# A change to a kernel

A Trainium2 kernel in raw Bass. Each change is traced through the code before it is run; then its result is given, and at the end why.

## The inputs

From the reference program:

~~~python
D_MODEL = 1024
BATCH = 1
SEQ = 512
DEPTH = 2
DEC_BATCH = 8
DEC_SEQ = 8
PAST_LEN = 1024
PAGE_SIZE = 128
HEAD_DIM = 64
SWA_WIDTH = D_MODEL // 2
N_Q_HEADS = SWA_WIDTH // HEAD_DIM
N_KV_HEADS = 2
Q_PER_KV = N_Q_HEADS // N_KV_HEADS
KV_WIDTH = N_KV_HEADS * HEAD_DIM
WINDOW = 128
ROPE_THETA = 500000.0
ROT_DIM = HEAD_DIM // 4
POOL_WINDOWS = (2, 4, 8, 16)
N_POOL_GROUPS = 4
POOL_WIDTH = D_MODEL // 4
POOL_GROUP = POOL_WIDTH // N_POOL_GROUPS
POOL_STATE = max(POOL_WINDOWS) - 1
N_MEM = 256
N_X_HEADS = 4
X_WIDTH = N_X_HEADS * HEAD_DIM
N_BRANCH = 3
IN_COLS = POOL_WIDTH + SWA_WIDTH + 2 * KV_WIDTH + X_WIDTH + N_BRANCH * D_MODEL
SPLITS = (POOL_WIDTH,
          POOL_WIDTH + SWA_WIDTH,
          POOL_WIDTH + SWA_WIDTH + KV_WIDTH,
          POOL_WIDTH + SWA_WIDTH + 2 * KV_WIDTH,
          POOL_WIDTH + SWA_WIDTH + 2 * KV_WIDTH + X_WIDTH)
D_FF = 256 * math.ceil(8 * D_MODEL / 3 / 256)
ALPHA = (2 * DEPTH) ** 0.25
BETA = (8 * DEPTH) ** -0.25
~~~

The reference program's inputs, by name, type and shape:

~~~text
x_prompt: float32 [1, 512, 1024]
x_sample: float32 [8, 8, 1024]
cache_swa_k: float32 [2, 8, 128, 2, 64]
cache_swa_v: float32 [2, 8, 128, 2, 64]
state_pool: float32 [2, 8, 15, 256]
cache_mem_k: float32 [2, 8, 256, 4, 64]
cache_mem_v: float32 [2, 8, 256, 4, 64]
mem_prompt: float32 [1, 256, 1024]
w_mem_k: float32 [2, 1024, 256]
w_mem_v: float32 [2, 1024, 256]
ffn1_w_gate: float32 [2, 1024, 2816]
ffn1_w_up: float32 [2, 1024, 2816]
ffn1_w_down: float32 [2, 2816, 1024]
ln1_g: float32 [2, 1024]
ln1_b: float32 [2, 1024]
w_in: float32 [2, 1024, 4352]
pool_mix: float32 [2, 4, 64, 64]
pool_scale: float32 [2, 256]
attn_sink: float32 [2, 8]
w_br_pool: float32 [2, 256, 1024]
w_br_swa: float32 [2, 512, 1024]
w_br_cross: float32 [2, 256, 1024]
w_o: float32 [2, 1024, 1024]
ln2_g: float32 [2, 1024]
ln2_b: float32 [2, 1024]
ffn2_w_gate: float32 [2, 1024, 2816]
ffn2_w_up: float32 [2, 1024, 2816]
ffn2_w_down: float32 [2, 2816, 1024]
ln3_g: float32 [2, 1024]
ln3_b: float32 [2, 1024]
~~~

## The kernel

This version passes the check below. Parts that the changes do not touch are left out, as marked.

~~~python
from contextlib import ExitStack
import concourse.bass as bass
from concourse import mybir
F32 = mybir.dt.float32
F32R = mybir.dt.float32r
ALU = mybir.AluOpType
ACT = mybir.ActivationFunctionType
AX = mybir.AxisListType
L = 2
P = 128
D = 1024
KC = D // P
# ... lines 13 to 39 left out
SEQ = []
# ... lines 41 to 43 left out
FU = len(SEQ)
PROD = 7 * FU
# ... lines 46 to 48 left out
def place(u, prod, first, late):
    if u == 0 and prod in first:
        return first.index(prod) + 1
    if prod in ("P4", "P3"):
        return 5 + 7 * u + ("P4", "P3").index(prod) + (1 if u + 1 in (FU, late) else 2)
    if prod == "P1":
        return 5 + 7 * (u - 1) + (3 if u == late else 1)
    return 5 + 7 * (u - 1) + 4 + ("P6", "P5", "P7", "P2").index(prod)
FIRST_RUN = ("P1", "P2", "P6", "P5", "P7")
FIRST_FILL = ("P1", "P6", "P5", "P7", "P2")
SLOT = {"P1": 0, "P6": 1, "P5": 2, "P7": 3, "P2": 4, "P4": 5, "P3": 6}
QUARTER = {"P1": 0, "P2": 1, "P4": 3}
SUM = {"P5": 0, "P6": 1, "P7": 2, "P3": 3}
FORM = {"P1": 0, "P2": 1, "P3": 2, "P5": 3, "P7": 4, "P6": 5, "P4": 6}
# ... lines 63 to 91 left out
def build(nc, wblk, wg, wd2, wd3, x0, mem0, cst_d, par_d, mks_d, mvs_d, kcs_d, vcs_d, sps_d,
          y_out, kT_out, v_out, poolp_out, pools_out, mk_out, mv_out, kc_out, vc_out):
    with ExitStack() as ctx:
# ... lines 95 to 120 left out
        hiA, loA = at("hiA", o_wa, [4 * 512], F32R), at("loA", o_wa + 8192, [4 * 512], F32R)
        rawA = at("rawA", o_wa + 16384, [2048])
        hiB, loB = at("hiB", o_wb, [3 * 512], F32R), at("loB", o_wb + 6144, [3 * 512], F32R)
        rawB = at("rawB", o_wb + 12288, [2048])
        sums = at("sums", o_wb + 20480, [4, 512])
        fraw = [rawA, rawB]
        raw = rawA[:, :].rearrange("p (s n) -> p s n", s=2)
        wh = hiA[:, :].rearrange("p (s n) -> p s n", s=2)
        wl = loA[:, :].rearrange("p (s n) -> p s n", s=2)
# ... lines 130 to 165 left out
        S = ctx.enter_context(nc.psum_tensor("S", [P, 2, 512], F32))
# ... lines 167 to 180 left out
        fraw_in = [sem("fraw_in0"), sem("fraw_in1")]
# ... lines 182 to 185 left out
        f_hi, f_lo, f_lo_p, f_sum = sem("f_hi"), sem("f_lo"), sem("f_lo_p"), sem("f_sum")
# ... lines 187 to 219 left out
        def done(fb, u, prod):
            if u < 0:
                return done(fb - 1, FU - 1, prod) if fb else 1
# ... lines 223 to 225 left out
        def lo_count(fb, u, prod):
            return 4 + (fb * FU + u) * 4 + ("P6", "P5", "P7", "P3").index(prod) + 1
        def lo_p_count(fb, u, prod):
            return 6 + (fb * FU + u) * 3 + ("P1", "P2", "P4").index(prod) + 1
        def unit_count(fb, u):
            return 2 + fb * FU + u + 1
# ... lines 232 to 237 left out
        def slot(parts, prod, n):
            s = SLOT[prod]
            return parts[s // 4][:, (s % 4) * 512:(s % 4) * 512 + n]
        def quarter(u, prod, n):
            return fraw[u % 2][:, QUARTER[prod] * n:QUARTER[prod] * n + n]
# ... lines 243 to 266 left out
                    return t[:, 0:1, :].rearrange("p a (b k) -> p a b k", b=2)
                return t[:, 0:512].rearrange("p (a b k) -> p a b k", a=1, b=2)
            if t is S:
                return t[:, :, :].rearrange("p a (b k) -> p a b k", b=2)
            return t[:, :].rearrange("p (a b k) -> p a b k", a=2, b=2)
        def out_parts(i):
            g = GROUPS[i]
            o = TP[:, 0, :]
            if g[0] == "swa":
                a = g[2] * HD
                return [(lambda y: y[a:a + HD, 2:6, g[1] * WIN:(g[1] + 1) * WIN],
                         o[a:a + HD, :].rearrange("p (g t) -> p g t", g=4))]
            if g[0] == "cross":
                return [(lambda y: y[:, 6:8, g[1] * WIN:(g[1] + 1) * WIN],
                         o[:, 0:256].rearrange("p (c t) -> p c t", c=2))]
            if g[0] == "swa_sample":
                return [(lambda y, kv=kv, gg=gg: y[kv * HD:(kv + 1) * HD, 2 + gg, T_PROMPT:T].rearrange("p (b t) -> p b t", b=8),
                         o.rearrange("p (b kv g t) -> p b kv g t", b=8, kv=2, g=4)[kv * HD:(kv + 1) * HD, :, kv, gg, :])
                        for kv in range(2) for gg in range(4)]
            return [(lambda y, c=c, h=h: y[h * HD:(h + 1) * HD, 6 + c, T_PROMPT:T].rearrange("p (b t) -> p b t", b=8),
                     o.rearrange("p (c b h t) -> p c b h t", c=2, b=8, h=4)[h * HD:(h + 1) * HD, c, :, 2 * c + h, :])
                    for c in range(2) for h in range(2)]
        def first_key(group):
            return WIN if group[0] == "swa" and group[1] == 0 else 0
        @block.sync
        def _(sp):
            def load_pair(qq):
                for s in range(2):
                    b = qq * 2 + s
                    if b >= 2:
                        sp.wait_ge(w_lo, b - 1)
                    sp.dma_start(raw[:, s, :], wblk[b]).then_inc(raw_in[s], 16)
            def load_unit(l, f, u):
                fb = l * 2 + f
# ... lines 301 to 306 stand in the diff
                    sp.wait_ge(blk_done, 2 * pq(l, Q_WO))
                unit = SEQ[u]
                if unit[0] == "G":
                    src = wg[fb * FC + unit[1]]
                elif unit[1] == 0:
                    src = wd2[fb * 4 + unit[2]]
                else:
                    src = wd3[fb * 12 + (unit[1] - 1) * 4 + unit[2]]
                sp.dma_start(fraw[u % 2][:, 0:4 * P * pairs_of(unit)], src).then_inc(fraw_in[u % 2], 16)
            for s in range(2):
                sp.dma_start(mem[:, 4 * s:4 * s + 4, :], mem0[:, 4 * s:4 * s + 4, :]).then_inc(mem_in[s], 16)
                sp.dma_start(raw[:, s, :], wblk[s]).then_inc(raw_in[s], 16)
            load_pair(1)
            sp.dma_start(x[:, :, :], x0).then_inc(x_in, 16)
            load_pair(2)
            sp.dma_start(cst[:, :], cst_d).then_inc(cst_in, 16)
            load_pair(3)
            load_unit(0, 0, 1)
            load_unit(0, 0, 0)
            sp.dma_start(par[:, :], par_d[0]).then_inc(par_in, 16)
            sp.wait_ge(pair_free[1], PAIR_MEM + 1)
            sp.wait_ge(pair_free[0], PAIR_MEM + 1)
            for l in range(L):
                sp.dma_start(mk_out[l], mtmp[:, l, 0:2 * N_MEM]).then_inc(mem_out, 16)
                sp.dma_start(mv_out[l], mtmp[:, l, 2 * N_MEM:]).then_inc(mem_out, 16)
            for l in range(L):
                for u in range(2, FU):
                    load_unit(l, 0, u)
                    if u == 6 and l > 0:
                        sp.wait_ge(xf_full, xf_full_count(l - 1, 2, 1, KC - 1))
                        sp.dma_start(par[:, :], par_d[l]).then_inc(par_in, 16)
                    if u == 8:
                        src = kcs_d[l].rearrange("p (b k) -> p b k", b=DEC_B)[:, :, DEC_T:WIN]
                        sp.dma_start(kc_out[l], src).then_inc(stored, 16)
                        sp.dma_start(vc_out[l], vcs_d[l, DEC_T:WIN, :]).then_inc(stored, 16)
                sp.wait_ge(f_done, done(2 * l, SEQ.index(("G", FC - 1)), "P3"))
                sp.dma_start(kcs[:, :, :].rearrange("p b k -> p (b k)"), kcs_d[l]).then_inc(caches_in, 16)
                sp.dma_start(vcs[:, :, :].rearrange("p b k -> p (b k)"), vcs_d[l]).then_inc(caches_in, 16)
                sp.dma_start(mcs[:, :, :].rearrange("p c k -> p (c k)"), mks_d[l]).then_inc(caches_in, 16)
                with nc.allow_non_contiguous_dma(reason="15 columns per sequence"):
# ... lines 347 to 352 stand in the diff
                sp.wait_ge(blk_done, pq(l, 0) * 2 + 2)
                sp.dma_start(mk[:, :, :].rearrange("p c k -> p (c k)"), mk_out[l]).then_inc(memkv_in, 16)
                sp.dma_start(mv[:, :, :].rearrange("p c k -> p (c k)"), mv_out[l]).then_inc(memkv_in, 16)
                for i in range(2, 6):
                    load_pair(pq(l, i))
                sp.wait_ge(scores_done, l * NG + 2)
                sp.dma_start(mcs[:, :, :].rearrange("p c k -> p (c k)"), mvs_d[l]).then_inc(values_in, 16)
                for i in range(6, 10):
                    load_pair(pq(l, i))
                sp.wait_ge(rope_done, l * 5 + 5)
                sp.dma_start(kT_out[l], k[:, 3 * WIN:T]).then_inc(stored, 16)
                sp.wait_ge(t_free, t_count(l, "v") + 2)
                sp.dma_start(v_out[l, 0:P], v[:, 3, :]).then_inc(stored, 16)
                sp.dma_start(v_out[l, P:P + 64], v[0:64, 4, :]).then_inc(stored, 16)
                sp.wait_ge(pair_free[0], n_use(l, Q_IN + 4) + 2)
                sp.wait_ge(pair_free[1], n_use(l, Q_IN + 4) + 2)
                sp.wait_ge(state_in, l * 32 + 32)
                with nc.allow_non_contiguous_dma(reason="15 columns per sequence"):
                    for c in range(2):
                        sp.dma_start(poolp_out[l, :, c, :], xpp[:, c, T_PROMPT:XP_P]).then_inc(stored, 16)
                        sp.dma_start(pools_out[l, :, c, :, :], xps[:, c, :, DEC_T:XP_S]).then_inc(stored, 16)
                for i in range(10, PAIRS):
                    load_pair(pq(l, i))
                for u in range(FU):
                    load_unit(l, 1, u)
                if l + 1 < L:
                    load_unit(l + 1, 0, 0)
                    load_unit(l + 1, 0, 1)
            for h in range(2):
                sp.wait_ge(xf_full, xf_full_count(L - 1, 2, h, KC - 1))
                sp.dma_start(y_out[:, :, half(h)], x[:, :, half(h)]).then_inc(final_out, 16)
            sp.wait_ge(final_out, 32)
            sp.wait_ge(stored, (2 + 7) * L * 16)
        @block.scalar
        def _(act):
            act.sem_inc(pair_free[0], 1)
            act.sem_inc(pair_free[1], 1)
            act.sem_inc(s_free, 1)
            act.sem_inc(t_free, 1)
# ... lines 392 to 396 left out
            def fill(fb, u, prod):
# ... lines 398 to 402 left out
                elif fb:
                    act.wait_ge(f_done, done(fb - 1, FU - 1, prod))
                if prod in SUM:
                    act.wait_ge(f_sum, (fb * FU + u) * 4 + SUM[prod] + 1)
                    src = sums[:, SUM[prod], 0:n]
                else:
                    act.wait_ge(fraw_in[u % 2], (fb * (FU // 2) + u // 2 + 1) * 16)
                    src = quarter(u, prod, n)
                nc.scalar.activation(slot((hiA, hiB), prod, n), src, ACT.Copy).then_inc(f_hi, 1)
# ... lines 412 to 439 left out
            def ffn(l, f):
                fb = l * 2 + f
                prime(ACT.Silu)
                for u in range(FU + 1):
                    g = u < FU and SEQ[u][0] == "G"
                    old = 0 < u and SEQ[u - 1][0] == "G"
                    odd = old and SEQ[u - 1][1] % 2
                    def fill_next(prod):
                        if u + 1 < FU:
                            fill(fb, u + 1, prod)
                    def fill_rest():
                        if u < FU:
                            fill(fb, u, "P4")
                            fill(fb, u, "P3")
# ... lines 454 to 465 left out
                    if u == TAIL:
# ... lines 467 to 470 left out
                        for prod in ("P1", "P6", "P5", "P7", "P2"):
                            fill_next(prod)
                        continue
                    if g:
                        act.wait_ge(f_done, done(fb, u, "P1"))
                        act.wait_ge(ep_free, unit_count(fb, u - 1))
                        nc.scalar.activation(p1[:, :], al[u % 2], ACT.Copy).then_inc(al_act, 1)
                    fill_next("P1")
                    fill_rest()
                    silu_before()
                    if g:
                        act.wait_ge(f_done, done(fb, u, "P6"))
                        act.wait_ge(de_free, unit_count(fb, u - 1))
                        nc.scalar.activation(u2[:, :], al[u % 2], ACT.Copy).then_inc(al_act, 1)
                    fill_next("P6")
                    round_hidden(0)
                    fill_next("P5")
                    if g:
                        act.wait_ge(f_done, done(fb, u, "P7"))
# ... lines 490 to 492 left out
                    fill_next("P7")
# ... lines 494 to 496 left out
                    fill_next("P2")
            def layer_norm(l, n):
                nxt = 2 * l + n
                prime(ACT.Sqrt)
                for h in range(2):
                    for c in range(KC):
# ... lines 503 to 506 left out
                        if h == 0 and c == 3:
                            if n == 0:
                                act.wait_ge(f_done, done(2 * l, FU - 1, "P7"))
# ... lines 510 to 524 left out
            def norm_plain(l):
                for h in range(2):
                    for c in range(KC):
# ... lines 528 to 530 left out
                        if c in BY_POOL:
                            act.drain()
                            last = nc.scalar.activation(x[:, c, half(h)], x[:, c, half(h)], ACT.Identity, bias=b)
                        last.then_inc(x_hi, 1)
            def norm_forms(l, n):
                fb = 2 * l + n
                for h in range(2):
                    for c in range(KC):
# ... lines 539 to 544 left out
                        act.drain()
# ... lines 546 to 553 left out
            for l in range(L):
# ... lines 555 to 581 left out
                def softmax_exp(i):
# ... lines 583 to 591 left out
                    if kind in ("cross", "cross_sample"):
                        last.then_inc(s_free, 1)
                        act.drain().then_inc(exp_done, 1)
# ... lines 595 to 632 left out
                        gi = i - 2
                        act.wait_ge(blk_done, pq(l, Q_GATES) * 2 + gi + 1)
                        nc.scalar.activation(two(gates[:, gi * T:(gi + 1) * T]), halves(pair[gi % 2]), ACT.Tanh,
                                             scale=0.5).then_inc(pair_free[gi % 2], 1)
                        round_w(pq(l, Q_GATES + 1 + gi // 2), gi % 2)
                    out_hi(i)
                act.wait_ge(stored, (2 + 7) * (l + 1) * 16)
                for i in range(2):
                    for n, (what, mm) in enumerate(MERGE_STEPS):
                        qq = pq(l, Q_MERGE + n // 2) + i * 5
                        act.wait_ge(blk_done, qq * 2 + n % 2 + 1)
                        if what < 3:
                            m_old = i * 2 + (mm - 4)
                            act.wait_ge(merge_sum, l * 8 + i * 4 + (mm - 4) + 1)
                            nc.scalar.activation(two(gates[:, (m_old * 3 + what) * T:(m_old * 3 + what + 1) * T]), halves(pair[n % 2]),
                                                 ACT.Tanh, scale=0.5).then_inc(pair_free[n % 2], 1)
                            round_w(qq + 1, n % 2)
                        else:
                            round_w(qq + 1, n % 2)
                            act.wait_ge(merge_sum, l * 8 + i * 4 + merge_order(mm) + 1)
                            m = i * 2 + mm
                            nc.scalar.activation(mgh[:, m * T:(m + 1) * T], tmp[:, merge_order(mm) % 2, 0:T],
                                                 ACT.Copy).then_inc(merge_hi, 1)
                for i in range(3):
                    for s in range(2):
                        round_w(pq(l, Q_WO) + i + 1, s)
                layer_norm(l, 1)
                norm_forms(l, 1)
                ffn(l, 1)
                layer_norm(l, 2)
                norm_forms(l, 2)
        @block.vector
        def _(dve):
            dve.sem_inc(al_free, 2)
# ... lines 667 to 681 stand in the diff
                                        ALU.subtract).then_inc(xf_lo[0], 1)
            def rest_of_odd(fb, i):
                dve.wait_ge(xf_hi[1], fb * KP + i + 1)
                nc.vector.tensor_tensor(xtl[:, i, 2, :], x[:, 2 * i + 1, TH:T], xth[:, i, 2, :].bitcast(F32),
                                        ALU.subtract).then_inc(xf_lo[1], 1)
            def rest_of_forms(fb, i):
                dve.wait_ge(xf_hi[2], fb * KP + i + 1)
                nc.vector.tensor_tensor(xtl[:, i, 3:7, :], tf[:, i % 2, :, :], xth[:, i, 3:7, :].bitcast(F32),
                                        ALU.subtract).then_inc(xf_lo[2], 1)
            nc.vector.memset(eps[:, :], LN_EPS)
            nc.vector.memset(small[:, 60:62], 1.0).then_inc(small_set, 1)
            for s in range(2):
                cs = slice(4 * s, 4 * s + 4)
                dve.wait_ge(mem_hi, s + 1)
                nc.vector.tensor_tensor(meml[:, cs, :], mem[:, cs, :], memh[:, cs, :].bitcast(F32), ALU.subtract).then_inc(mem_ready, 1)
                rest_w(0, s)
            for i in range(1, PAIR_MEM):
                for s in range(2):
                    rest_w(i, s)
            for i in range(KP):
# ... lines 702 to 709 stand in the diff
                                               op0=ALU.mult, op1=ALU.add).then_inc(pair_free[s], 1)
                dve.drain()
                nc.vector.tensor_tensor(lnsum[:, :], lnsum[:, :], xm, ALU.add)
                dve.drain()
            def ffn(l, f):
                fb = l * 2 + f
                def onto_x(u, m, h, bank, first):
                    xm = x[:, 2 * SEQ[u][2] + m, half(h)]
                    if first and SEQ[u][1] == 0:
                        return nc.vector.scalar_tensor_tensor(out=xm, in0=xm, scalar=ALPHA, in1=bank,
                                                              op0=ALU.mult, op1=ALU.add)
                    dve.drain()
                    return nc.vector.tensor_tensor(xm, xm, bank, ALU.add)
                def into_sum(u, h, m):
                    if SEQ[u][1] != len(PARTS) - 1 or (SEQ[u][2], m) == (0, 0):
                        return
                    a = x[:, 0, half(h)] if SEQ[u][2] == 0 else lnsum[:, half(h)]
                    dve.drain()
                    nc.vector.tensor_tensor(lnsum[:, half(h)], a, x[:, 2 * SEQ[u][2] + m, half(h)], ALU.add)
                for u in range(FU + 1):
                    g = u < FU and SEQ[u][0] == "G"
                    d = u < FU and not g
                    g_old = 0 < u and SEQ[u - 1][0] == "G"
                    d_old = 0 < u and not g_old
                    odd = g_old and SEQ[u - 1][1] % 2
                    r, r_old = u % 2, (u - 1) % 2
                    def p1_of_down():
                        if d:
                            dve.wait_ge(f_done, done(fb, u, "P1"))
                            onto_x(u, 0, 0, al[r], True).then_inc(al_dve, 1)
                    def finish_before():
                        if g_old:
                            dve.wait_ge(f_done, done(fb, u - 1, "P4"))
                            dve.wait_ge(c11_silu, g_count(fb, u - 1))
                            nc.vector.scalar_tensor_tensor(out=hf[:, odd, :], in0=c11[:, :], scalar=0.5, in1=al[r_old],
                                                           op0=ALU.mult, op1=ALU.mult).then_inc(al_free, 1)
                            dve.wait_ge(f_done, done(fb, u - 1, "P3"))
                            nc.vector.tensor_tensor(c12[:, :], u2[:, :], de[r_old], ALU.add).then_inc(de_free, 1)
                        if d_old:
                            dve.wait_ge(f_done, done(fb, u - 1, "P4"))
                            onto_x(u - 1, 1, 0, al[r_old], True).then_inc(al_free, 1)
                            into_sum(u - 1, 0, 0)
                            into_sum(u - 1, 0, 1)
                            dve.wait_ge(f_done, done(fb, u - 1, "P3"))
                            onto_x(u - 1, 0, 1, de[r_old], False).then_inc(de_free, 1)
                            into_sum(u - 1, 1, 0)
                            into_sum(u - 1, 1, 1)
                    def hidden_second():
                        if g_old:
                            dve.wait_ge(c12_silu, g_count(fb, u - 1))
                            last = nc.vector.scalar_tensor_tensor(out=hf[:, 2 if odd else 7, :], in0=c12[:, :], scalar=0.5,
                                                                  in1=c22[:, :], op0=ALU.mult, op1=ALU.mult)
                            if odd:
                                last.then_inc(h_pair, 1)
                    def p6_of_down():
                        if d:
                            dve.wait_ge(f_done, done(fb, u, "P6"))
                            onto_x(u, 0, 1, al[r], True).then_inc(al_dve, 1)
                    def hidden_sums():
                        if odd:
                            dve.drain()
                            nc.vector.tensor_tensor(hf[:, 3, :], hf[:, 7, :], hf[:, 0, :], ALU.subtract)
                            nc.vector.tensor_tensor(hf[:, 4, :], hf[:, 2, :], hf[:, 7, :], ALU.subtract)
                            dve.drain()
                            nc.vector.tensor_tensor(hf[:, 5, :], hf[:, 2, :], hf[:, 3, :], ALU.subtract)
                            dve.drain()
                            nc.vector.tensor_tensor(hf[:, 6, :], hf[:, 1, :], hf[:, 5, :], ALU.subtract).then_inc(h_sums, 1)
                    def rest_of_hidden(group):
                        if odd:
                            n = SEQ[u - 1][1] // 2
                            forms = slice(3 * group, 3 + 4 * group)
                            dve.wait_ge(h_hi, h_count(fb, n, group))
                            nc.vector.tensor_tensor(htl[:, n % 3, forms, :], hf[:, forms, :],
# ... lines 783 to 789 stand in the diff
                            dve.wait_ge(f_done, done(fb, u, "P5"))
                            if g_old and not odd:
                                dve.drain()
                            nc.vector.tensor_tensor(c22[:, :], u3[:, :], de[r], ALU.add).then_inc(de_read, 1)
                        if d:
                            dve.wait_ge(f_done, done(fb, u, "P7"))
                            onto_x(u, 1, 1, al[r], True).then_inc(al_dve, 1)
                            onto_x(u, 1, 1, de[r], False).then_inc(de_read, 1)
                    if u == TAIL:
                        finish_before()
                        hidden_second()
# ... lines 801 to 826 stand in the diff
                        nc.vector.tensor_tensor(c11[:, :], p1[:, :], ep[r], ALU.add).then_inc(ep_free, 1)
# ... lines 828 to 833 stand in the diff
                    nc.vector.tensor_tensor(x[:, c, half(h)], x[:, c, half(h)], TP[:, h, 0:TH], ALU.subtract).then_inc(cent, 1)
            def reciprocal(h):
                nc.vector.reciprocal(lnstd[:, half(h)], lnstd[:, half(h)])
                dve.drain()
            def scale(n, h, c):
                g = par[:, P_LN + 16 * n + c:P_LN + 16 * n + c + 1]
                xc = x[:, c, half(h)]
                nc.vector.scalar_tensor_tensor(out=xc, in0=xc, scalar=g, in1=lnstd[:, half(h)],
                                               op0=ALU.mult, op1=ALU.mult).then_inc(normed, 1)
            def norm_plain(l):
                dve.drain().then_inc(sum_ready, 2)
                center(l, 0, 0)
                rest_w(pq(l, Q_IN), 0)
                center(l, 0, 1)
                dve.drain().then_inc(t_free, 1)
                rest_w(pq(l, Q_IN), 1)
                for h in range(2):
                    if h == 0:
                        dve.wait_ge(std_ready, l * 3 + 1)
                    else:
                        dve.wait_ge(s_free, s_count(l, "var0") + 2)
                    reciprocal(h)
                    for c in range(KC + 1):
                        if c < KC:
                            scale(0, h, c)
                        if c - 1 in BY_DVE:
                            b = par[:, P_LN + 8 + c - 1:P_LN + 8 + c]
                            dve.wait_ge(x_hi, x_hi_count(l, h, c - 1))
                            nc.vector.scalar_tensor_tensor(out=xl[:, c - 1, half(h)], in0=x[:, c - 1, half(h)], scalar=b,
                                                           in1=xh[:, c - 1, half(h)].bitcast(F32), op0=ALU.add,
                                                           op1=ALU.subtract).then_inc(x_lo, 1)
            def norm_forms(l, n):
                fb = 2 * l + n
                forms = fb < 2 * L
                if n == 1:
                    tail = [(6, 0), (7, 1)]
                    def residual(h):
                        for m, s in tail:
                            xm = x[:, m, half(h)]
                            last = nc.vector.scalar_tensor_tensor(out=xm, in0=xm, scalar=ALPHA, in1=pair[s][:, h, 0:TH],
                                                                  op0=ALU.mult, op1=ALU.add)
                            if h == 1:
                                last.then_inc(pair_free[s], 1)
                            dve.drain()
                            nc.vector.tensor_tensor(lnsum[:, half(h)], lnsum[:, half(h)], xm, ALU.add)
                        dve.drain().then_inc(sum_ready, 1)
                    dve.wait_ge(half_done, l + 1)
                    residual(0)
                    center(l, n, 0)
                    dve.wait_ge(blk_done, 2 * pq(l, PAIRS))
                    residual(1)
                    center(l, n, 1)
                else:
                    dve.drain().then_inc(sum_ready, 2)
                    center(l, n, 0)
# ... lines 889 to 896 stand in the diff
                    scale(n, 0, c)
                    if forms and c % 2 and c > 1:
                        rest_of_even(fb, c // 2 - 1)
                dve.wait_ge(s_free, s_count(l, f"var{n}") + 2)
                reciprocal(1)
                for c in range(KC):
                    scale(n, 1, c)
                    if forms and c % 2:
                        if c == 1:
                            rest_of_even(fb, KP - 1)
                        else:
                            rest_of_odd(fb, c // 2 - 1)
                        if c > 3:
                            rest_of_forms(fb, c // 2 - 2)
                if forms:
                    rest_of_odd(fb, KP - 1)
                    rest_of_forms(fb, KP - 2)
                    rest_of_forms(fb, KP - 1)
            for l in range(L):
                ffn(l, 0)
                dve.wait_ge(par_in, l * 16 + 16)
                norm_plain(l)
                nc.vector.tensor_scalar(par[:, P_SCALE:P_SCALE + 2], par[:, P_SCALE:P_SCALE + 2], 0.5, None, ALU.mult)
                nc.vector.tensor_scalar(small[:, 32:41], par[:, P_SINK:P_SINK + 9], -1.0, None, ALU.mult)
                nc.vector.memset(xpp[:, :, 0:POOL_STATE], 0.0)
                nc.vector.memset(qbd, 0.0)
                nc.vector.memset(xbd, 0.0)
                def rope(i):
                    dst = q[:, i, :] if i < 4 else k[:, :]
                    dve.drain()
                    dve.wait_ge(rot_done, l * 5 + i + 1)
                    nc.vector.tensor_tensor(dst, tmp[:, i % 2, 0:T], cst[:, C_COS:C_COS + T], ALU.mult)
                    nc.vector.tensor_tensor(two(prob[0][:, 0:T]), two(cst[:, C_SIN:C_SIN + T]), halves(S), ALU.mult).then_inc(s_free, 1)
                    dve.drain()
# ... lines 931 to 951 left out
                def softmax_max(i):
# ... lines 953 to 969 left out
                    if masked:
                        dve.drain()
# ... lines 972 to 975 left out
                    if masked:
                        dve.drain()
                        if kind == "swa":
                            kv = GROUPS[i][2]
                            nc.vector.tensor_tensor(small[:, 0:4], small[:, 0:4], small[:, 32 + 4 * kv:36 + 4 * kv], ALU.min)
                            dve.drain()
                            last = nc.vector.tensor_tensor(small[:, 4:8], small[:, 0:4],
                                                           par[:, P_SINK + 4 * kv:P_SINK + 4 * kv + 4], ALU.add)
                        else:
                            nc.vector.tensor_scalar(small[:, 0:4], small[:, 0:4], small[:, 40:41], None, ALU.min)
                            dve.drain()
                            last = nc.vector.tensor_scalar(small[:, 4:8], small[:, 0:4], par[:, P_SROW:P_SROW + 1], None, ALU.add)
                    last.then_inc(max_ready, 1)
                def softmax_div(i):
# ... lines 990 to 993 left out
                    if kind in ("swa", "swa_sample"):
                        nc.vector.tensor_tensor(small[:, 8:12], small[:, 8:12], small[:, 16:20], ALU.add)
                        dve.drain()
                    nc.vector.reciprocal(small[:, 20:20 + nj], small[:, 8:8 + nj])
                    dve.drain()
# ... lines 999 to 1005 left out
                def out_lo(i):
                    dve.wait_ge(y_hi, y_before(i) + 1)
                    for dst, src in out_parts(i):
                        last = nc.vector.tensor_tensor(dst(yl), src, dst(yh).bitcast(F32), ALU.subtract)
                    last.then_inc(t_free, 1)
                def pool_lo(c):
                    dve.wait_ge(y_hi, l * (NG + 2) + 4 + 2 * c + 1)
                    nc.vector.scalar_tensor_tensor(out=two(yl[:, c, :]), in0=halves(S), scalar=par[:, P_SCALE + c:P_SCALE + c + 1],
                                                   in1=two(yh[:, c, :]).bitcast(F32), op0=ALU.mult, op1=ALU.subtract).then_inc(s_free, 1)
# ... lines 1015 to 1026 left out
                for i in range(2):
                    for n, (what, mm) in enumerate(MERGE_STEPS):
                        qq = pq(l, Q_MERGE + n // 2) + i * 5
                        rest_w(qq + 1, n % 2)
                        if what == 3:
                            o = merge_order(mm)
                            m = i * 2 + mm
                            gslot = (i * 2 + mm % 4) * 3
                            acc = tmp[:, o % 2, 0:T]
                            dve.wait_ge(blk_done, qq * 2 + n % 2 + 1)
                            if mm >= 4:
                                for s in range(2):
                                    n_gate = max(k for k in range(s, n, 2) if MERGE_STEPS[k][1] == mm)
                                    dve.wait_ge(pair_free[s], n_use(l, Q_MERGE + n_gate // 2) + i * 5 + 2)
                            part = (acc, tmp[:, 2, 0:T], tmp[:, 3, 0:T])
                            sources = [(2, pair[n % 2], pair_free[n % 2]), (0, S, s_free), (1, TP, t_free)]
                            if n == len(MERGE_STEPS) - 1:
                                sources[0:2] = sources[1::-1]
                            for (b, ps, freed), out in zip(sources, part):
                                g = gates[:, (gslot + b) * T:(gslot + b + 1) * T]
                                nc.vector.scalar_tensor_tensor(out=two(out), in0=two(g), scalar=1.0, in1=halves(ps),
                                                               op0=ALU.add, op1=ALU.mult).then_inc(freed, 1)
                            dve.drain()
                            nc.vector.tensor_tensor(acc, acc, part[1], ALU.add)
                            dve.drain()
                            nc.vector.tensor_tensor(acc, acc, part[2], ALU.add).then_inc(merge_sum, 1)
                            dve.wait_ge(merge_hi, l * 8 + i * 4 + o + 1)
                            mt = slice(m * T, (m + 1) * T)
                            nc.vector.tensor_tensor(mgl[:, mt], acc, mgh[:, mt].bitcast(F32), ALU.subtract).then_inc(merge_ready, 1)
                nc.vector.memset(lnsum[:, :], 0.0)
                dve.drain()
                dve.wait_ge(x_full, x_full_count(l))
                for i in range(3):
                    for s in range(2):
                        qq = pq(l, Q_WO) + i
                        rest_w(qq + 1, s)
                        dve.wait_ge(blk_done, qq * 2 + s + 1)
                        add_residual(l, i * 2 + s, s)
                norm_forms(l, 1)
                ffn(l, 1)
# ... lines 1067 to 1073 stand in the diff
                        pool.wait_ge(x_hi, x_hi_count(l, h, c))
                        nc.gpsimd.tensor_tensor(xl[:, c, half(h)], x[:, c, half(h)], xh[:, c, half(h)].bitcast(F32),
                                                ALU.subtract).then_inc(x_lo_p, 1)
                for h in range(2):
                    for c in BY_DVE:
                        b = par[:, P_LN + 8 + c:P_LN + 8 + c + 1]
# ... lines 1080 to 1109 stand in the diff
                    b21, b22 = x[:, 2 * i + 1, 0:TH], x[:, 2 * i + 1, TH:T]
                    t1, t3, t2, t4 = (tf[:, i % 2, j, :] for j in range(4))
                    if fb == 0:
                        pool.wait_ge(x_in, 16)
                    else:
                        pool.wait_ge(xf_full, xf_full_count((fb - 1) // 2, (fb - 1) % 2 + 1, 1, 2 * i + 1))
                    if i >= 2:
                        pool.wait_ge(xf_lo[2], fb * KP + i - 1)
                    nc.gpsimd.tensor_tensor(t1, b12, b11, ALU.subtract)
                    nc.gpsimd.tensor_tensor(t3, b22, b12, ALU.subtract)
                    pool.drain()
                    nc.gpsimd.tensor_tensor(t2, b22, t1, ALU.subtract)
                    pool.drain()
                    nc.gpsimd.tensor_tensor(t4, b21, t2, ALU.subtract)
# ... lines 1124 to 1132 stand in the diff
                            tmp[:, t, XP_P:TMP].rearrange("p (b t) -> p b t", b=DEC_B))
                src = (xpp[:, c, :].unsqueeze(1), xps[:, c, :, :])
                w, reach = 1, 0
                out = []
                bufs = [view(t0), view(t1)]
                for step in range(2 if c == 0 else 4):
                    dst = bufs[step % 2]
                    reach += w
                    for d, s in zip(dst, src):
                        n = s.shape[-1]
                        nc.gpsimd.tensor_tensor(d[:, :, reach:n], s[:, :, reach:n], s[:, :, reach - w:n - w], ALU.add)
                    pool.drain()
                    w *= 2
                    src = dst
                return bufs
            forms(0)
            prepare(0, 0)
            pool.wait_ge(cst_in, 16)
            for l in range(L):
                ffn(2 * l)
                pool.wait_ge(par_in, l * 16 + 16)
                finish_norm(l)
                pool.wait_ge(rope_done, l * 5 + 5)
                pool.wait_ge(state_in, l * 32 + 32)
                for c in range(2):
                    pool.wait_ge(pair_free[c], n_use(l, Q_IN + 4) + 2)
                    bufs = windows(c, 2, 3)
                    dp = tmp[:, c, 0:T_PROMPT]
                    ds_ = tmp[:, c, T_PROMPT:T].rearrange("p (b t) -> p b t", b=DEC_B)
                    for h in range(2):
                        a = slice(h * 64, h * 64 + 64)
                        iv = cst[a, C_INVW + c:C_INVW + c + 1]
                        wp, ws = bufs[h]
                        nc.gpsimd.tensor_scalar(dp[a, :], wp[a, 0, POOL_STATE:XP_P], iv, 0.0, ALU.mult, ALU.add)
                        nc.gpsimd.tensor_scalar(ds_[a], ws[a, :, POOL_STATE:XP_S], iv, 0.0, ALU.mult, ALU.add)
                    pool.drain()
# ... lines 1169 to 1173 left out
                    pool.drain()
                    nc.gpsimd.tensor_tensor(dp, dp, xpp[:, c, POOL_STATE:XP_P], ALU.subtract)
                    nc.gpsimd.tensor_tensor(ds_, ds_, xps[:, c, :, POOL_STATE:XP_S], ALU.subtract)
                    pool.drain().then_inc(diff_ready, 1)
# ... lines 1178 to 1184 left out
        def _(pe):
            pe.sem_inc(f_done, 1)
# ... lines 1187 to 1270 left out
            def product(fb, u, prod):
                unit = SEQ[u]
                n, r = pairs_of(unit), u % 2
                if prod in SUM:
                    pe.wait_ge(f_lo, lo_count(fb, u, prod))
                else:
                    pe.wait_ge(f_lo_p, lo_p_count(fb, u, prod))
                read, count = (al_act, g_count(fb, u) * 3) if unit[0] == "G" else (al_dve, (d_count(fb, u) + 1) * 3)
                if prod == "P1":
                    pe.wait_ge(al_free, unit_count(fb, u - 2))
                elif prod == "P6":
                    pe.wait_ge(read, count - 2)
                elif prod == "P7":
                    pe.wait_ge(read, count - 1)
                elif prod == "P4":
                    pe.wait_ge(read, count)
                elif prod == "P5":
                    pe.wait_ge(de_free, unit_count(fb, u - 2))
                elif prod == "P3":
# ... lines 1290 to 1292 left out
                bank = (ep if prod == "P2" else de if prod in ("P5", "P3") else al)[r]
                form, group = FORM[prod], FORM[prod] // 3
                for i in range(n):
# ... lines 1296 to 1306 left out
                    wt_hi = slot((hiA, hiB), prod, n * P)[:, cols]
                    wt_lo = slot((loA, loB), prod, n * P)[:, cols]
                    start = i == 0 and prod in ("P1", "P5", "P2")
# ... lines 1310 to 1313 left out
            def ffn(fb):
                for prod in FIRST_RUN:
                    product(fb, 0, prod)
                for u in range(1, FU):
                    if u != TAIL:
                        product(fb, u, "P1")
                    product(fb, u - 1, "P4")
                    product(fb, u - 1, "P3")
                    if u == TAIL:
                        product(fb, u, "P1")
                    for prod in ("P6", "P5", "P7", "P2"):
                        product(fb, u, prod)
                product(fb, FU - 1, "P4")
                product(fb, FU - 1, "P3")
# ... lines 1328 to 1606 left out
    sp = a["state_pool"].reshape(L, DEC_B, POOL_STATE, 2, P)
# ... lines 1608 to 1651 left out
~~~

## The check

Each version is built for the chip and then run in the instruction-level simulator with its race detector on. The run must end, and the outputs must be finite and agree with the reference within bounds. A version can fail by a data race, a semaphore race, a deadlock, NaN or inf, wrong values, a read of memory that it has not written, or a refusal by the build. The simulator fills memory that was never written with NaN and refuses most reads of bytes that still belong to an earlier tile. The race detector takes semaphore waits and drains, with what follows from them, as order. Queue order serves between TensorE's matmuls and transposes, except in the row-tile case below; on another engine it does not order a compute instruction's write after an earlier compute instruction's read, whatever the distance. It also counts as data races, when nothing orders them, two engines on one PSUM bank and 32-partition quadrant, reads included; two matmuls from different row tiles of one tiling mode into one bank and quadrant; and two Pool instructions in which different Q7 cores both read or both write the same 16 partitions, the cores being counted from each operand's start partition. A wait on an engine's compute instruction covers its earlier compute instructions. Most reads of SBUF or PSUM bytes last written under another tensor's name are refused, padding included.

## Change 1, to the kernel above

~~~diff
--- before.py
+++ after.py
@@ -301,6 +301,7 @@
                 if u >= 2 or (f == 0 and l > 0):
                     before = (fb, u - 2) if u >= 2 else (fb - 1, FU + u - 2)
                     sp.wait_ge(f_lo_p, lo_p_count(*before, "P4"))
+                    sp.wait_ge(f_sum, (before[0] * FU + before[1] + 1) * 4)
                 elif u == 0:
                     sp.wait_ge(w_lo, 2 * (pq(l, PAIRS) if f else PAIR_MEM))
                 elif f == 1:
@@ -347,6 +348,7 @@
                     for c in range(2):
                         sp.dma_start(xps[:, c, :, 0:POOL_STATE], sps_d[l, :, c, :, :]).then_inc(state_in, 16)
                 sp.wait_ge(f_lo_p, lo_p_count(2 * l, FU - 2, "P4"))
+                sp.wait_ge(f_sum, (2 * l * FU + FU - 1) * 4)
                 load_pair(pq(l, 0))
                 load_pair(pq(l, 1))
                 sp.wait_ge(mem_out, 64)
@@ -667,15 +669,15 @@
             dve.sem_inc(de_read, 2)
             dve.sem_inc(de_free, 2)
             dve.sem_inc(ep_free, 2)
-            dve.sem_inc(f_lo, 4)
+            dve.sem_inc(f_lo_p, 6)
             def rest_w(qq, s):
                 dve.wait_ge(w_hi, qq * 2 + s + 1)
                 nc.vector.tensor_tensor(wl[:, s, :], raw[:, s, :], wh[:, s, :].bitcast(F32), ALU.subtract).then_inc(w_lo, 1)
-            def rest_of_sum(fb, u, prod):
+            def rest_of_quarter(fb, u, prod):
                 n = pairs_of(SEQ[u]) * P
                 dve.wait_ge(f_hi, filled(fb, u, prod))
-                nc.vector.tensor_tensor(slot((loA, loB), prod, n), sums[:, SUM[prod], 0:n],
-                                        slot((hiA, hiB), prod, n).bitcast(F32), ALU.subtract).then_inc(f_lo, 1)
+                nc.vector.tensor_tensor(slot((loA, loB), prod, n), quarter(u, prod, n),
+                                        slot((hiA, hiB), prod, n).bitcast(F32), ALU.subtract).then_inc(f_lo_p, 1)
             def rest_of_even(fb, i):
                 dve.wait_ge(xf_hi[0], fb * KP + i + 1)
                 nc.vector.tensor_tensor(xtl[:, i, 0:2, :], x[:, 2 * i:2 * i + 2, 0:TH], xth[:, i, 0:2, :].bitcast(F32),
@@ -702,8 +704,8 @@
                 rest_of_even(0, i)
                 rest_of_odd(0, i)
                 rest_of_forms(0, i)
-            for prod in ("P6", "P5", "P7"):
-                rest_of_sum(0, 0, prod)
+            for prod in ("P1", "P2"):
+                rest_of_quarter(0, 0, prod)
             def add_residual(l, m, s):
                 xm = x[:, m, :]
                 nc.vector.scalar_tensor_tensor(out=two(xm), in0=two(xm), scalar=ALPHA, in1=halves(pair[s]),
@@ -783,7 +785,7 @@
                                                     hth[:, n % 3, forms, :].bitcast(F32), ALU.subtract).then_inc(h_lo, 1)
                     def rest_of_next(prod):
                         if u + 1 < FU:
-                            rest_of_sum(fb, u + 1, prod)
+                            rest_of_quarter(fb, u + 1, prod)
                     def p5_and_p7():
                         if g:
                             dve.wait_ge(al_act, g_count(fb, u) * 3)
@@ -801,26 +803,23 @@
                         hidden_sums()
                         rest_of_hidden(0)
                         rest_of_hidden(1)
-                        rest_of_sum(fb, u, "P3")
+                        rest_of_quarter(fb, u, "P4")
                         p1_of_down()
+                        rest_of_next("P1")
                         p6_of_down()
-                        rest_of_next("P6")
-                        rest_of_next("P5")
                         p5_and_p7()
                     else:
                         p1_of_down()
                         finish_before()
                         if u < FU:
-                            rest_of_sum(fb, u, "P3")
+                            rest_of_quarter(fb, u, "P4")
+                            rest_of_next("P1")
                         hidden_second()
                         p6_of_down()
                         hidden_sums()
-                        rest_of_next("P6")
                         rest_of_hidden(0)
-                        rest_of_next("P5")
                         p5_and_p7()
                         rest_of_hidden(1)
-                    rest_of_next("P7")
                     if g:
                         dve.wait_ge(f_done, done(fb, u, "P2"))
                         dve.wait_ge(al_act, g_count(fb, u) * 3 - 2)
@@ -828,6 +827,7 @@
                     if d:
                         dve.wait_ge(f_done, done(fb, u, "P2"))
                         onto_x(u, 0, 0, ep[r], False).then_inc(ep_free, 1)
+                    rest_of_next("P2")
             def center(l, n, h):
                 dve.wait_ge(mean_done, l * 6 + (2 * n + h + 1))
                 for c in range(KC):
@@ -889,8 +889,8 @@
                     center(l, n, 1)
                 dve.drain().then_inc(t_free, 1)
                 if forms:
-                    for prod in ("P6", "P5", "P7"):
-                        rest_of_sum(fb, 0, prod)
+                    for prod in ("P1", "P2"):
+                        rest_of_quarter(fb, 0, prod)
                 dve.wait_ge(std_ready, l * 3 + n + 1)
                 reciprocal(0)
                 for c in range(KC):
@@ -1067,7 +1067,7 @@
                 norm_forms(l, 2)
         @block.gpsimd
         def _(pool):
-            pool.sem_inc(f_lo_p, 6)
+            pool.sem_inc(f_lo, 4)
             def finish_norm(l):
                 for h in range(2):
                     for c in BY_POOL:
@@ -1080,30 +1080,27 @@
                         pool.wait_ge(*x_split(l, h, c))
                         nc.gpsimd.tensor_tensor(x[:, c, half(h)], x[:, c, half(h)], b.to_broadcast([P, TH]),
                                                 ALU.add).then_inc(x_full, 1)
-            def rest_of_quarter(fb, u, prod):
+            def rest_of_sum(fb, u, prod):
                 n = pairs_of(SEQ[u]) * P
                 pool.wait_ge(f_hi, filled(fb, u, prod))
-                nc.gpsimd.tensor_tensor(slot((loA, loB), prod, n), quarter(u, prod, n),
-                                        slot((hiA, hiB), prod, n).bitcast(F32), ALU.subtract).then_inc(f_lo_p, 1)
+                nc.gpsimd.tensor_tensor(slot((loA, loB), prod, n), sums[:, SUM[prod], 0:n],
+                                        slot((hiA, hiB), prod, n).bitcast(F32), ALU.subtract).then_inc(f_lo, 1)
             def prepare(fb, u):
                 n = pairs_of(SEQ[u]) * P
                 a11, a12, a21, a22 = (fraw[u % 2][:, i * n:(i + 1) * n] for i in range(4))
                 s1, s2, s3, s4 = (sums[:, i, 0:n] for i in range(4))
                 pool.wait_ge(fraw_in[u % 2], (fb * (FU // 2) + u // 2 + 1) * 16)
-                pool.wait_ge(f_lo, lo_count(fb, u - 1, "P5"))
                 if fb % 2 and u == 0:
                     pool.wait_ge(blk_done, 2 * pq(fb // 2, Q_WO))
+                pool.drain()
                 nc.gpsimd.tensor_tensor(s1, a21, a22, ALU.add).then_inc(f_sum, 1)
                 pool.drain()
-                pool.wait_ge(f_lo, lo_count(fb, u - 1, "P6"))
                 nc.gpsimd.tensor_tensor(s2, s1, a11, ALU.subtract).then_inc(f_sum, 1)
-                rest_of_quarter(fb, u, "P1")
-                pool.wait_ge(f_lo, lo_count(fb, u - 1, "P7"))
                 nc.gpsimd.tensor_tensor(s3, a11, a21, ALU.subtract).then_inc(f_sum, 1)
                 pool.drain()
-                pool.wait_ge(f_lo, lo_count(fb, u - 1, "P3"))
                 nc.gpsimd.tensor_tensor(s4, a12, s2, ALU.subtract).then_inc(f_sum, 1)
-                rest_of_quarter(fb, u, "P2")
+                for prod in ("P6", "P5", "P7"):
+                    rest_of_sum(fb, u, prod)
             def forms(fb):
                 for i in range(KP):
                     b11, b12 = x[:, 2 * i, 0:TH], x[:, 2 * i, TH:T]
@@ -1124,9 +1121,9 @@
                     pool.drain().then_inc(xf_sums, 1)
             def ffn(fb):
                 for u in range(1, FU):
-                    rest_of_quarter(fb, u - 1, "P4")
+                    rest_of_sum(fb, u - 1, "P3")
                     prepare(fb, u)
-                rest_of_quarter(fb, FU - 1, "P4")
+                rest_of_sum(fb, FU - 1, "P3")
             def windows(c, t0, t1):
                 def view(t):
                     return (tmp[:, t, 0:XP_P].unsqueeze(1),
~~~

### Trace

**Step 1. Hunks in order.**
- `load_unit`: SP adds a wait on `f_sum` for unit `before` beside the `f_lo_p` wait.
- SP before `load_pair(pq(l, 0))`: the same for unit FU-2.
- DVE start: primes `f_lo_p` by 6, and `f_lo` no longer. `rest_of_sum` becomes `rest_of_quarter` (reads `fraw`, increments `f_lo_p`).
- DVE prologue: P1, P2 of unit 0 replace P6, P5, P7.
- `rest_of_next`: calls the quarter form.
- DVE `ffn`: P4(u), P1(u+1) go after `finish_before`, and P2(u+1) at the end. P3, P6, P5, P7 leave.
- `norm_forms`: P1, P2 of unit 0.
- Pool: primes `f_lo` by 4. `rest_of_sum` reads `sums` and increments `f_lo`. `prepare` loses four `f_lo` waits and gains a leading drain. P3 replaces P4 in `ffn`.

**Step 2. Do the counts still follow each new producer's order?**
DVE emits P1(0), P2(0), then P4(0), P1(1), P2(1), P4(1). `lo_p_count` gives 7, 8, 9, 10, 11, 12. At u = FU-1 only P4 is emitted, and at u = FU nothing, so each fb adds 3·FU. Pool emits P6, P5, P7 of unit 0 and then P3(0): 5, 6, 7, 8, matching `lo_count`. Each semaphore has one incrementing engine among the printed lines, and its priming comes first there. No wait can be met by a mixture.

**Step 3. Do the removed `f_lo` waits in `prepare` expose `sums`?**
They kept s1..s4 from being overwritten under DVE's reads. Those reads are now Pool's. Take u = 5: `rest_of_sum(fb, 4, "P3")` first waits for `filled(fb, 4, "P3")`. ACT fills P6, P5, P7 of unit 4 earlier than P3(4), so all four ACT reads are finished. Pool's own reads are closed by `pool.drain()` before s1. At u = 0 of a later fb, the last `rest_of_sum(fb, FU - 1, "P3")` played that part.

**Step 4. Read after write inside Pool.**
s1 is followed by a drain and then s2. s3 reads only raw data. A second drain precedes s4, which reads s2. The residuals of P6 (s2), P5 (s1) and P7 (s3) come after that drain. P3 reads s4 with no later drain. Is it ordered? ACT's fill waits `f_sum` at SUM["P3"]+1 = 4 of the unit, and Pool waits on that fill's `f_hi`. The completion wait closes it. All these operands span 128 partitions, so each Q7 core stays on its own 16.

**Step 5. Are raw bytes safe from SP?**
`fraw[0]` for unit 2 may be overwritten by unit 4 after `f_lo_p` of P4(2) and `f_sum` = (fb·FU+3)·4. Readers are ACT's P1, P2, P4 fills, DVE's residuals and Pool's sums. P4 is last on both ACT and DVE, and DVE's P4 waits its `f_hi`. Pool's s4 is the fourth increment and covers the earlier sums. Formerly `f_lo_p` from Pool covered these reads; the new wait supplies exactly that. For `load_pair(pq(l, 0))`, (2l·FU+FU-1)·4 is all of unit FU-2, the last even unit using rawA. DVE's read of fresh raw data follows `fraw_in` through ACT and `f_hi`.

**Step 6. The lo slots.**
The two engines write disjoint 512-column slots. Slots 0 to 3 alias `wl`. A lo write follows the hi fill, and printed fills wait `f_done` of the former product or, at a boundary, waits partly in lines 398 to 402, left out. PE reads hi and lo of a product together, so the order freeing hi also frees lo. DVE's new write of loB for P2 at fb = 1 comes in `norm_forms` after `blk_done` at `2 * pq(l, PAIRS)`, later than the `Q_WO` count Pool formerly waited for.

**Step 7. Can the new DVE order deadlock? Unit 0.**
DVE's prologue waits `f_hi` of P2(0), the fifth fill. ACT needs s1..s3 from Pool, and Pool's `forms(0)` needs `xf_lo[2]`, which DVE issues before these residuals. PE runs P1, P2, P6: `f_lo_p` 7 and 8 are both in DVE's prologue. No cycle appears.

**Step 8. Middle trip, u = 5.**
DVE needs P4(4) and P3(4) finished. Their residuals are from DVE's trip 4 and from Pool. It then waits ACT's P4(5), which stands behind fill P1(6). That fill needs raw unit 6, hence `f_lo_p` of P4(4), issued in DVE's trip 4. It also needs P1(5) done, whose residual is likewise from trip 4 and whose `al_free` comes from the `finish_before` preceding it. P2(6) is requested at the end of trip 5, after P2(5) is done and after `ep_free`; fill P2(6) waits P2(5), and PE asks for P2(6) late. Pool asks for P7(5) before P3(5), in ACT's order, and releases s4(5) before any of them.

**Step 9. TAIL.**
The old code waited P3(TAIL) where P4(TAIL) is now waited, and P4 is filled earlier. `p1_of_down()` then precedes P1(TAIL+1), whose fill needs P1(TAIL) done. PE's P1(TAIL) residual came in the previous trip. PE's P6 needs only the first `al_dve`, already given. No loop closes.

**Step 10. Does DVE lose an order that the old chain gave?**
c11 is read in `finish_before` and rewritten at the trip's end; between lie the drain in `hidden_sums` or the one under `g_old and not odd`. `hf[:, 0:3]` is read by `rest_of_hidden(0)` and `hf[:, 0]` rewritten next trip: `c11_silu` must follow the c11 written at the previous trip's end (its producer is in left-out lines), which covers that read. `onto_x` for later parts and `into_sum` drain themselves.

**Step 11. Boundary in `norm_forms`.**
DVE now waits P2(fb,0) instead of P7(fb,0) before `reciprocal(0)`. Lines 506, 510 to 524, 539 to 544 and 546 to 553, left out, hold ACT's placement. `FIRST_FILL` puts P2 directly after P7. A printed reason for ACT to hold P2 until DVE scales x does not exist.

**Step 12. Weighing.**
The riskiest new access is SP's overwrite of `fraw` under Pool's sum reads, closed by `sp.wait_ge(f_sum, (before[0] * FU + before[1] + 1) * 4)`. The arithmetic is unchanged and operands are legal SBUF fp32 on both engines. The remaining doubt is ACT's hidden P2 placement at the norm. The forecast is a pass.

Verdict before the run: it passes the check (chance of passing: 85 in 100).

### Result

The version passed the check. It also gave the right result on a Trainium2 chip.

## Why change 1 passed

A near version failed with a data race:

~~~text
RaceCondition: Single-core race (core 0)
WRITE(rawA_59) without proper synchronization with prior op READ(rawA_59) which is Pool instruction #25, but this WRITE is only synchronized with Pool instructions through #24. The current op is SDMA packets on HWDGE queue of SP (qSPDynamicHW) engines 0,1,2,3,4,5,6,7,8,9,10,11,12,13,14,15 (#19 on engine 0).
Prior Instruction I-12165 :  PL TensorTensor out=[dt.float32@sums_63_set+1536:[[2048, 128], [1, 512]]] in=[dt.float32@rawA_59_set+512:[[2048, 128], [1, 512]], dt.float32@sums_63_set+512:[[2048, 128], [1, 512]]] op=AluOpType.subtract  update:S[f_sum]++1
[cut]
~~~

From that version to this one:

~~~diff
--- before.py
+++ after.py
@@ -302,4 +302,5 @@
                     before = (fb, u - 2) if u >= 2 else (fb - 1, FU + u - 2)
                     sp.wait_ge(f_lo_p, lo_p_count(*before, "P4"))
+                    sp.wait_ge(f_sum, (before[0] * FU + before[1] + 1) * 4)
                 elif u == 0:
                     sp.wait_ge(w_lo, 2 * (pq(l, PAIRS) if f else PAIR_MEM))
@@ -348,4 +349,5 @@
                         sp.dma_start(xps[:, c, :, 0:POOL_STATE], sps_d[l, :, c, :, :]).then_inc(state_in, 16)
                 sp.wait_ge(f_lo_p, lo_p_count(2 * l, FU - 2, "P4"))
+                sp.wait_ge(f_sum, (2 * l * FU + FU - 1) * 4)
                 load_pair(pq(l, 0))
                 load_pair(pq(l, 1))
~~~

The raw buffers were the easiest place to break. Before the change, Pool issued the P4 residual after `prepare`, so `f_lo_p` told SP that Pool's sums had read `fraw`. Now DVE issues it. It waits for ACT's P4 fill, which reads the raw quarter directly. ACT fills P3, the one that waits for s4, only after P4. P7's fill does require s3, so `f_lo_p` for P4 proves Pool's work through s3 but not s4.

The near version's message matches: synchronized "through #24", racing with Pool #25, whose operands are `rawA` + 512 and `sums` + 512 into `sums` + 1536. That is `s4 = a12 - s2`. The writer is an SP DMA. Counting SP's printed DMAs from 0, #19 is `load_unit(0, 0, 2)`, so the pair is likely unit 2's load against unit 0's s4.

`sp.wait_ge(f_sum, (before[0] * FU + before[1] + 1) * 4)` asks for 4 there, which is s4's own increment, and closes the gap. The second wait, `(2 * l * FU + FU - 1) * 4`, guards the same read of unit FU-2 before `load_pair(pq(l, 0))`; its removal alone was not run.

The deciding rule comes from the message: an SP DMA's write needs a wait that covers the prior Pool read. The code shows which increment does so.

The trace in hindsight. The forecast was right. Step 5 decided it: it named SP's overwrite of `fraw`, the Pool cover that was lost and the `f_sum` wait that replaces it. It did not spell out that P3 is filled after P4, which leaves exactly s4 uncovered.

Step 10's "`hf[:, 0:3]` is read by `rest_of_hidden(0)`" agrees with `slice(3 * group, 3 + 4 * group)`, which is 0:3 for group 0. 

Steps 6, 10 and 11 rested partly on left-out lines of ACT. The pass settles their doubts about fill order, `c11_silu` and the norm's P2 fill for the simulator, and the chip result was also right.

To carry over. When a residual moves to another engine and its semaphore also released a buffer to DMA, list every reader the old increment covered. Check that the new waits reach the last of them, here the fourth sum.
